# A change to a kernel

A Trainium2 kernel in Tile for eight cores. Each change is traced through the code before it is run; then its result is given, and at the end why.

## The inputs

From the reference program:

~~~python
D_MODEL = 2048
BATCH = 1
SEQ = 256
DEPTH = 1
CHUNK = 64
H_A = 8
DK_A = 128
DV_A = 128
D_A = H_A * DK_A
H_B = 8
DH_B = 128
D_B = H_B * DH_B
N_PAST_CHUNKS = 8
BAND = N_PAST_CHUNKS + 1
REL_FUTURE = CHUNK - 1
REL_PAST = 2 * CHUNK - 1
N_REL = REL_FUTURE + REL_PAST + 1
D_FF = -(-8 * D_MODEL // (3 * 256)) * 256
N_IN = 4 * D_A + 3 * D_B + 2 * D_MODEL
EPS = 1e-6
kernel_name = "hybrid_hgrn2_chunkattn_gated_block"
_drawn_inputs = setup_float32
def setup_float32(seed: int = 0) -> dict:
    key = jax.random.key(0)
    ks = jax.random.split(key, 16)
    f32 = jnp.float32
    def nrm(k, shape, scale):
        return jax.random.normal(k, shape, f32) * scale
    return {
        "x": nrm(ks[0], (BATCH, SEQ, D_MODEL), 1.0),
        "w_in": nrm(ks[1], (DEPTH, D_MODEL, N_IN), D_MODEL ** -0.5),
        "b_gate": nrm(ks[2], (DEPTH, 2 * D_MODEL), 0.02),
        "norm_mix": 1.0 + nrm(ks[3], (DEPTH, D_MODEL), 0.02),
        "norm_ffn": 1.0 + nrm(ks[4], (DEPTH, D_MODEL), 0.02),
        "hgrn_lb_logits": nrm(ks[5], (DEPTH + 1, D_A), 0.5),
        "hgrn_out_gain": 1.0 + nrm(ks[6], (DEPTH, D_A), 0.02),
        "q_gain": 1.0 + nrm(ks[7], (DEPTH, DH_B), 0.02),
        "k_gain": 1.0 + nrm(ks[8], (DEPTH, DH_B), 0.02),
        "rel_bias": nrm(ks[9], (DEPTH, H_B, N_REL), 0.1),
        "w_proj_a": nrm(ks[10], (DEPTH, D_A, D_MODEL), D_A ** -0.5),
        "w_proj_b": nrm(ks[11], (DEPTH, D_B, D_MODEL), D_B ** -0.5),
        "w_out": nrm(ks[12], (DEPTH, D_MODEL, D_MODEL), D_MODEL ** -0.5),
        "w_ffn_in": nrm(ks[13], (DEPTH, D_MODEL, 2 * D_FF), D_MODEL ** -0.5),
        "w_ffn_out": nrm(ks[14], (DEPTH, D_FF, D_MODEL), D_FF ** -0.5),
    }
def setup_float32(seed=0):
    import zlib
    import numpy as np
    out = dict(_drawn_inputs(seed))
    spreads = {}
    factors = {'b_gate': 8.0,
     'norm_mix': 5.508,
     'norm_ffn': 16.623,
     'hgrn_lb_logits': 2.881,
     'hgrn_out_gain': 7.943,
     'q_gain': 8.0,
     'k_gain': 8.0,
     'rel_bias': 24.472}
    for name, (base, spread) in spreads.items():
        noise = np.random.default_rng([zlib.crc32(name.encode()), seed]).standard_normal(out[name].shape)
        drawn = base * np.exp(spread * noise) if base else spread * noise
        out[name] = __import__('jax').numpy.asarray(drawn.astype(out[name].dtype))
    for name, factor in factors.items():
        out[name] = (out[name] * factor).astype(out[name].dtype)
    return out
def setup_inputs():
    return {k: jnp.asarray(v).astype(jnp.bfloat16) for k, v in setup_float32(0).items()}
~~~

## The kernel

This version passes the check below.

~~~python
import numpy as np
import ml_dtypes
from concourse import bass, mybir
ACT = mybir.ActivationFunctionType
OP = mybir.AluOpType
BF = mybir.dt.bfloat16
F32 = mybir.dt.float32
I32 = mybir.dt.int32
AX = mybir.AxisListType
GROUPS = [list(range(8))]
EIGHT = ("core_a", "core_b", "hbm")
EPS = 1e-6
D = 2048
KT = 16
FH = 704
SYNC = mybir.DependencyInfo(mybir.DependencyClass.Sync, mybir.DependencyReason.DATA)
LEVELS = (128, 64, 32, 16, 8, 4, 2, 1)
C_ID, C_J, C_MASK, C_BLK = 0, 128, 256, 448
def input_shard_spec():
    return {
        "norm_ffn": (None, EIGHT),
        "hgrn_lb_logits": (None, EIGHT),
        "hgrn_out_gain": (None, EIGHT),
        "rel_bias": (None, EIGHT, None),
        "w_proj_a": (None, None, EIGHT),
        "w_proj_b": (None, None, EIGHT),
        "w_out": (None, None, EIGHT),
        "w_ffn_out": (None, None, EIGHT),
    }
def _constants():
    c = np.zeros((128, 576), np.float32)
    c[:, C_ID : C_ID + 128] = np.eye(128)
    c[:, C_J : C_J + 128] = np.eye(128)[::-1]
    s = (np.arange(128) % 32)[:, None]
    t = np.arange(32)[None, :]
    for j, b in enumerate((16, 8, 4, 2, 1)):
        ok = (s // (2 * b) == t // (2 * b)) & (s % (2 * b) < b) & (t % (2 * b) >= b)
        c[:, C_MASK + 32 * j : C_MASK + 32 * j + 32] = ok
    c[:, C_MASK + 160 : C_MASK + 192] = s == t
    c[:, C_BLK : C_BLK + 128] = (np.arange(128)[:, None] // 32) == (np.arange(128)[None, :] // 32)
    return c.astype(ml_dtypes.bfloat16)
def kernel(tc, ins, outs):
    nc = tc.nc
    V, S, P, T, Q = nc.vector, nc.scalar, nc.gpsimd, nc.tensor, nc.sync
    out = outs[0]
    consts = nc.inline_tensor(_constants(), name="consts_tab")
    relx = nc.dram_tensor("relx", [384], BF)
    with (
        tc.sbuf_pool(name="sb", bufs=1) as sb,
        tc.psum_pool(name="psA", bufs=4) as psA,
        tc.psum_pool(name="psB", bufs=4) as psB,
        tc.manual_schedule(engines={mybir.EngineType.PE, mybir.EngineType.SP, mybir.EngineType.DVE, mybir.EngineType.Activation, mybir.EngineType.Pool}),
    ):
        def bank(pool=psA):
            return pool.tile([128, 512], F32, name="bank", tag="bank")
        def bankb():
            return bank(psB)
        def tl(shape, dt, name, tag=None):
            return sb.tile(shape, dt, name=name, tag=tag or name)
        cst = tl([128, 576], BF, "cst")
        zid = tl([128, 384], BF, "zid")
        ones = tl([128, 1], BF, "ones")
        ident = cst[:, C_ID : C_ID + 128]
        anti = cst[:, C_J : C_J + 128]
        mask = cst[:, C_MASK : C_MASK + 192]
        blk = cst[:, C_BLK : C_BLK + 128]
        w_fq = tl([128, 2, KT, 128], BF, "w_fq", "s_fq")
        w_qk = tl([128, KT, 256], BF, "w_qk", "s_b")
        w_v = tl([128, KT, 128], BF, "w_v")
        w_ig = tl([128, KT, 256], BF, "w_ig", "s_ig")
        w_g = tl([128, KT, 512], BF, "w_g", "s_g")
        w_pa = tl([128, 8, 256], BF, "w_pa")
        w_pb = tl([128, 8, 256], BF, "w_pb")
        w_o = tl([128, KT, 256], BF, "w_o")
        w_fhi = tl([128, KT, 2, 320], BF, "w_fhi")
        w_half = tl([128, KT, 2, 64], BF, "w_half", "s_half")
        w_flo = tl([128, KT, 2, 384], BF, "w_flo")
        x_own = tl([128, 2, 256], BF, "x_own")
        x_sb = tl([128, 2, D], BF, "x_sb", "s_x")
        hT = tl([128, KT, 256], BF, "hT", "s_h")
        rmix = tl([16, 128], BF, "rmix")
        rows = tl([16, 128], BF, "rows")
        gmix = tl([128, 16], F32, "gmix")
        cols = tl([128, 16], F32, "cols")
        onesf = tl([128, 256], F32, "onesf")
        mhalf = tl([128, 4], F32, "mhalf")
        V.memset(rows[:], 0.0)
        V.memset(mhalf[:], -0.5)
        V.memset(onesf[:], 1.0)
        V.memset(ones[:], 1.0)
        V.memset(zid[:], 0.0)
        def rpow(dst, src):
            P.tensor_tensor(dst, src, mhalf[:, 0 : src.shape[-1]], OP.pow)
        snd = [[tl([128, 8, 128], BF, f"snd{i}{h}") for h in range(2)] for i in range(2)]
        for t in snd:
            for h in range(2):
                V.memset(t[h][:], 0.0)
        order = []
        depth = [4]
        def load(dst, src, after=None):
            n = depth[0]
            i = Q.dma_start(out=dst, in_=src).ins
            for dep in ([order[-n].name] if len(order) >= n else []) + ([after.name] if after else []):
                tc.add_manual_dep(i, dep, SYNC, reason="load order")
            order.append(i)
            return i
        Q.dma_start(out=rmix[:], in_=ins["norm_mix"][0, :].rearrange("(k p) -> k p", p=128))
        Q.dma_start(out=cst[:, 0:128], in_=consts[:, 0:128])
        xv = ins["x"][0].rearrange("(h p) d -> p h d", p=128)
        for c in range(2):
            load(x_sb[:, :, 512 * c : 512 * c + 512], xv[:, :, 512 * c : 512 * c + 512])
        tc.keep_in_program_order(S.preload_act_table_set("exp_and_others"))
        P.dma_start(out=rows[6:8], in_=ins["hgrn_lb_logits"][:, :])
        P.dma_start(out=rows[8:9], in_=ins["q_gain"][:, :])
        P.dma_start(out=rows[9:10], in_=ins["k_gain"][:, :])
        P.dma_start(out=rows[0:2], in_=ins["norm_ffn"][0, :].rearrange("(k p) -> k p", p=128))
        pid_q = nc.sync.partition_id()
        pid_p = nc.gpsimd.partition_id()
        pid_s = nc.scalar.partition_id()
        pid_v = nc.vector.partition_id()
        rel_row = tl([1, 384], BF, "rel_row")
        gain_bc = tl([128, 128], BF, "gain_bc")
        for j in range(2):
            P.dma_start(
                out=rows[2 + 2 * j : 4 + 2 * j],
                in_=ins["b_gate"][0, bass.ds(pid_p * 256 + D * j, 256)].rearrange("(k p) -> k p", p=128),
            )
        P.dma_start(out=rel_row[:, 64:255], in_=ins["rel_bias"][0, :, :])
        P.dma_start(out=cst[:, 128:576], in_=consts[:, 128:576])
        P.dma_start(out=gain_bc[:], in_=ins["hgrn_out_gain"][0, :].partition_broadcast(128))
        wi = ins["w_in"][0].rearrange("(k p) n -> p k n", p=128)
        def load_x(c):
            load(x_sb[:, :, 512 * c : 512 * c + 512], xv[:, :, 512 * c : 512 * c + 512])
        def load_qk(ks):
            for k in ks:
                load(w_qk[:, k : k + 4], wi[:, k : k + 4, bass.ds(pid_q * 256 + 4096, 256)])
        def load_heads(dst, ty):
            for k in range(0, KT, 4):
                load(dst[:, k : k + 4], wi[:, k : k + 4, bass.ds(pid_q * 128 + 1024 * ty, 128)])
        def load_ig(ks, after=None):
            for k in ks:
                load(w_ig[:, k : k + 4], wi[:, k : k + 4, bass.ds(pid_q * 256 + 2048, 256)], after)
                after = None
        def load_gates(j, ks, after=None):
            for k in ks:
                load(
                    w_g[:, k : k + 4, 256 * j : 256 * j + 256],
                    wi[:, k : k + 4, bass.ds(pid_q * 256 + 7168 + D * j, 256)],
                    after,
                )
                after = None
        K4 = range(0, KT, 4)
        load_qk(K4[:1])
        load_x(2)
        load_x(3)
        load_qk(K4[1:])
        load_heads(w_fq[:, 0], 1)
        load_ig(K4[:2])
        def load_proj():
            for w, nm in ((w_pb, "w_proj_b"), (w_pa, "w_proj_a")):
                for k in range(0, 8, 4):
                    load(w[:, k : k + 4], ins[nm][0].rearrange("(k p) n -> p k n", p=128)[:, k : k + 4])
        def load_out(after):
            for k in range(0, KT, 4):
                load(w_o[:, k : k + 4], ins["w_out"][0].rearrange("(k p) n -> p k n", p=128)[:, k : k + 4], after if k == 0 else None)
        wf = ins["w_ffn_in"][0].rearrange("(r e p) n -> p e r n", e=2, p=128)
        def load_ffn(hi, ks, after):
            t, c0, w = (w_fhi, 384, 320) if hi else (w_flo, 0, 384)
            n = ks.step
            for k in ks:
                for u in range(2):
                    load(t[:, k : k + n, u], wf[:, k // 8, k % 8 : k % 8 + n, bass.ds(pid_q * FH + 5632 * u + c0, w)], after)
                    after = None
        def warm(n):
            p = bank()
            for _ in range(n):
                T.matmul(p[:, 0:384], zid[:, 0:128], zid[:], start=True, stop=True)
        warm(6)
        pc = bankb()
        T.matmul(pc[:, 0:16], rmix[:], ident[0:16, 0:16], start=True, stop=True)
        V.tensor_copy(gmix[:], pc[:, 0:16])
        warm(2)
        ss8 = tl([128, 2, 5], F32, "ss8")
        V.memset(ss8[:, :, 4:5], EPS)
        ss = tl([128, 2], F32, "ss")
        rstd = tl([128, 2], F32, "rstd")
        junk = tl([128, D], BF, "junk", "s_E")
        diag = tl([128, 256], F32, "diag")
        R = tl([128, 256], F32, "R")
        hbg = tl([128, 4], F32, "hbg")
        lb = tl([128, 8], F32, "lb")
        qk = tl([128, 1], F32, "qk")
        G = tl([128, 256], BF, "G")
        c1, c2, c4, nc4 = (lb[:, i : i + 1] for i in (2, 3, 4, 5))
        pqk = [bank() for _ in range(2)]
        def project_qk(ks):
            for k in ks:
                for h in range(2):
                    T.matmul(pqk[h][:, 0:256], hT[:, k, 128 * h : 128 * h + 128], w_qk[:, k], start=k == 0, stop=k == KT - 1)
        def transpose(c):
            for h in range(2):
                pt = bankb()
                for j in range(4):
                    k = 4 * c + j
                    T.matmul(pt[:, 128 * j : 128 * j + 128], x_sb[:, h, 128 * k : 128 * k + 128], ident, start=True, stop=True)
                hs = slice(128 * h, 128 * h + 128)
                V.tensor_tensor(
                    hT[:, 4 * c : 4 * c + 4, hs],
                    pt[:].rearrange("p (k t) -> p k t", k=4),
                    gmix[:, 4 * c : 4 * c + 4].unsqueeze(2).to_broadcast([128, 4, 128]),
                    OP.mult,
                )
            for h in range(2):
                S.activation(junk[:, 512 * c : 512 * c + 512], x_sb[:, h, 512 * c : 512 * c + 512], ACT.Square, scale=D**-0.5, accum_out=ss8[:, h, c : c + 1])
        transpose(0)
        transpose(1)
        project_qk(range(0, 4))
        transpose(2)
        transpose(3)
        project_qk(range(4, KT))
        V.reduce_sum(ss[:], ss8[:], axis=AX.X)
        V.tensor_copy(zid[:, 128:256], ident)
        trow = tl([1, 128], BF, "trow")
        srow = tl([1, 128], BF, "srow")
        V.memset(trow[:], 0.0)
        V.memset(trow[:, 0:64], 1.0)
        V.memset(srow[:], 0.0)
        V.memset(srow[:, 64:128], -1e30)
        V.tensor_copy(rel_row[:, 0:64], rel_row[:, 64:65].to_broadcast([1, 64]))
        V.tensor_copy(rel_row[:, 255:384], rel_row[:, 254:255].to_broadcast([1, 129]))
        rpow(rstd[:], ss[:])
        for h in range(2):
            V.tensor_scalar(diag[:, 128 * h : 128 * h + 128], ident, rstd[:, h : h + 1], None, OP.mult)
        P.dma_start(out=relx[:].rearrange("(o n) -> o n", o=1), in_=rel_row[:])
        def tables():
            T.matmul(pc[:, 16:32], rows[:], ident[0:16, 0:16], start=True, stop=True)
            V.tensor_copy(cols[:], pc[:, 16:32])
            V.tensor_tensor(lb[:, 0:1], cols[:, 7:8], cols[:, 6:7], OP.subtract)
            S.activation(lb[:, 0:1], lb[:, 0:1], ACT.Exp)
            V.tensor_tensor(qk[:], cols[:, 8:9], cols[:, 9:10], OP.mult)
            V.tensor_scalar(hbg[:], cols[:, 2:6], 0.5, None, OP.mult)
            V.tensor_scalar(lb[:, 0:1], lb[:, 0:1], 1.0, None, OP.add)
            V.tensor_scalar(qk[:], qk[:], 128.0**-0.5, None, OP.mult)
            V.reciprocal(lb[:, 1:2], lb[:, 0:1])
            V.tensor_scalar(lb[:, 2:3], lb[:, 1:2], 0.5, 0.5, OP.mult, OP.add)
            V.tensor_scalar(lb[:, 3:4], lb[:, 1:2], -0.5, 0.5, OP.mult, OP.add)
            V.tensor_scalar(lb[:, 4:5], lb[:, 1:2], -0.25, 0.25, OP.mult, OP.add)
            V.tensor_scalar(lb[:, 5:6], lb[:, 1:2], 0.25, -0.25, OP.mult, OP.add)
        def scale_rows():
            pR = bankb()
            for h in range(2):
                w = slice(128 * h, 128 * h + 128)
                T.matmul(pR[:, w], onesf[:, 0:128], diag[:, w], start=True, stop=True)
            S.copy(R[:], pR[:, 0:256])
        xf = tl([128, 256], F32, "xf")
        th = tl([128, 256], F32, "th")
        thq = tl([128, 256], F32, "thq")
        lf = tl([128, 256], F32, "lf")
        b = tl([128, 256], F32, "b")
        k_ = tl([128, 256], BF, "k_")
        q_ = tl([128, 256], BF, "q_")
        d = tl([128, 8, 256], F32, "d", "s_x")
        E_ = tl([128, 8, 256], BF, "E", "s_E")
        qke = tl([128, 16, 256], BF, "qke", "s_qk")
        qe, ke = qke[:, 0:8], qke[:, 8:16]
        natB = tl([128, 2, 256], BF, "natB")
        natI = tl([128, 2, 256], BF, "natI")
        natV = tl([128, 256], BF, "natV")
        xq = tl([128, 256], F32, "xq")
        def sides(ap, B):
            v = ap.rearrange("p (n w) -> p n w", w=2 * B)
            return v[:, :, 0:B], v[:, :, B : 2 * B]
        def level_diff(ls, p1, p2):
            for l in ls:
                B = LEVELS[l]
                bl, br = sides(b[:], B)
                dl, dr = sides(d[:, l], B)
                mid = bl[:, :, B - 1 : B].to_broadcast([128, 128 // B, B])
                (P if B in p1 else V).tensor_tensor(dl, mid, bl, OP.subtract)
                (P if B in p2 else V).tensor_tensor(dr, br, mid, OP.subtract)
        def level_mult(l0, l1):
            n = l1 - l0
            V.tensor_tensor(ke[:, l0:l1], E_[:, l0:l1], k_[:].unsqueeze(1).to_broadcast([128, n, 256]), OP.mult)
            V.tensor_tensor(qe[:, l0:l1], E_[:, l0:l1], q_[:].unsqueeze(1).to_broadcast([128, n, 256]), OP.mult)
        def project(w):
            p = [bank() for _ in range(2)]
            n = w.shape[-1]
            for k in range(KT):
                for h in range(2):
                    T.matmul(p[h][:, 0:n], hT[:, k, 128 * h : 128 * h + 128], w[:, k], start=k == 0, stop=k == KT - 1)
                if k % 4 == 3 and k < KT - 1:
                    yield
            result["nat"] = p
        def hgrn_front():
            V.tensor_tensor(xf[:], pf[:, 0:256], R[:], OP.mult)
            S.activation(th[:], xf[:], ACT.Tanh, scale=0.5)
            S.preload_act_table_set("natural_log_exp_and_others")
            S.activation(lf[:], th[:], ACT.Ln, bias=c1, scale=c2)
            S.preload_act_table_set("exp_and_others")
            V.tensor_scalar(k_[:], th[:], nc4, c4, OP.mult, OP.add)
        def hgrn_scan():
            V.tensor_tensor_scan(b[:], onesf[:], lf[:], 0.0, OP.mult, OP.add)
            level_diff(range(0, 3), (32,), (32,))
        def hgrn_q():
            V.tensor_tensor(xq[:], pq[:, 0:256], R[:], OP.mult)
            S.activation(thq[:], xq[:], ACT.Tanh, scale=0.5)
        def hgrn_exp(l0, l1):
            S.activation(E_[:, l0:l1], d[:, l0:l1], ACT.Exp)
        def hgrn_mid():
            for l, B in enumerate(LEVELS[:3]):
                el, er = sides(E_[:, l], B)
                V.tensor_tensor(sides(ke[:, l], B)[0], el, sides(k_[:], B)[0], OP.mult)
                V.tensor_tensor(sides(qe[:, l], B)[1], er, sides(q_[:], B)[1], OP.mult)
            level_mult(3, 6)
        anchors = {}
        kk = tl([128, 4, 129], F32, "kk")
        V.memset(kk[:, :, 128:129], EPS)
        result = {}
        def attention():
            s4 = tl([128, 4], F32, "s4")
            r4 = tl([128, 4], F32, "r4")
            nb = natB[:].rearrange("p z (h c) -> p (z h) c", h=2)
            V.scalar_tensor_tensor(kk[:, :, 0:128], nb, 1.0 / 128, nb, OP.mult, OP.mult)
            V.reduce_sum(s4[:], kk[:], axis=AX.X)
            rpow(r4[:], s4[:])
            yield
            qn = tl([128, 4, 128], BF, "qn")
            pt = bankb()
            for c in (2, 3, 0, 1):
                V.tensor_scalar(qn[:, c], natB[:, c // 2, 128 * (c % 2) : 128 * (c % 2) + 128], r4[:, c : c + 1], None, OP.mult)
            for c in (2, 3, 0, 1):
                T.matmul(pt[:, 128 * c : 128 * c + 128], qn[:, c], ident, start=True, stop=True)
            yield
            qT = tl([128, 256], BF, "qT")
            kT = tl([128, 256], BF, "kT")
            S.copy(kT[:], pt[:, 256:512])
            S.activation(qT[:], pt[:, 0:256], ACT.Copy, scale=qk[:])
            yield
            sc = bankb()
            for h, j in ((0, 0), (1, 0), (1, 1)):
                o = sc[:, 128 * (h + j) : 128 * (h + j) + 128]
                T.matmul(o, G[:, 0:128] if j == h else G[:, 128:256], anti, start=True, stop=False)
                if j == h:
                    T.matmul(o, trow[:], srow[:], start=False, stop=False)
                T.matmul(o, qT[:, 128 * h : 128 * h + 128], kT[:, 128 * j : 128 * j + 128], start=False, stop=True)
            yield
            mx = tl([128, 2], F32, "mx")
            sm = tl([128, 2], F32, "sm")
            pr = [tl([128, 128 + 128 * h], BF, f"pr{h}") for h in range(2)]
            ws = [slice(0, 128), slice(128, 384)]
            for h in range(2):
                V.reduce_max(mx[:, h : h + 1], sc[:, ws[h]], axis=AX.X)
            V.tensor_scalar(mx[:], mx[:], -1.0, None, OP.mult)
            for h in range(2):
                S.activation(pr[h][:], sc[:, ws[h]], ACT.Exp, bias=mx[:, h : h + 1], accum_out=sm[:, h : h + 1])
            yield
            V.reciprocal(sm[:], sm[:])
            for h in range(2):
                V.tensor_scalar(pr[h][:], pr[h][:], sm[:, h : h + 1], None, OP.mult)
            pp = bankb()
            for c in range(3):
                T.matmul(pp[:, 128 * c : 128 * c + 128], pr[0][:] if c == 0 else pr[1][:, 128 * c - 128 : 128 * c], ident, start=True, stop=True)
            pT = tl([128, 384], BF, "pT")
            S.copy(pT[:], pp[:, 0:384])
            yield
            po = bankb()
            T.matmul(po[:, 0:128], natV[:, 0:128], pT[:, 0:128], start=True, stop=True)
            T.matmul(po[:, 128:256], natV[:, 0:128], pT[:, 128:256], start=True, stop=False)
            T.matmul(po[:, 128:256], natV[:, 128:256], pT[:, 256:384], start=False, stop=True)
            ys = tl([128, 256], BF, "ysB")
            S.activation(ys[:], po[:, 0:256], ACT.Copy, scale=0.5)
            gather(yB[:], ys[:])
        sc_a = bankb()
        V.memset(sc_a[:, 0:256], 0.0)
        def hgrn_scores():
            sc = sc_a
            sd = bankb()
            T.matmul(sc[:, 256:384], ke[:, 0, 0:128], qe[:, 0, 128:256], start=True, stop=True)
            for h in range(2):
                t0 = 128 * h
                T.matmul(sc[0:64, t0 + 64 : t0 + 128], ke[:, 1, t0 : t0 + 64], qe[:, 1, t0 + 64 : t0 + 128], start=True, stop=True)
                for m in range(2):
                    s0 = t0 + 64 * m
                    T.matmul(sc[64 * m : 64 * m + 32, s0 + 32 : s0 + 64], ke[:, 2, s0 : s0 + 32], qe[:, 2, s0 + 32 : s0 + 64], start=True, stop=True)
            for h in range(2):
                for m in range(4):
                    w = slice(128 * h + 32 * m, 128 * h + 32 * m + 32)
                    for j in range(6):
                        kk = ke[:, 3 + j, w] if j < 5 else k_[:, w]
                        qq = qe[:, 3 + j, w] if j < 5 else q_[:, w]
                        c = 192 * h + 32 * j
                        T.matmul(sd[32 * m : 32 * m + 32, c : c + 32], kk, qq, start=True, stop=True)
            xT = tl([128, 128], BF, "xT")
            S.copy(xT[:], sc[:, 256:384])
            yield
            mk = tl([128, 2, 6, 32], F32, "mk")
            V.tensor_tensor(
                mk[:],
                sd[:, 0:384].rearrange("p (h j t) -> p h j t", h=2, j=6),
                mask.rearrange("p (j t) -> p j t", j=6).unsqueeze(1).to_broadcast([128, 2, 6, 32]),
                OP.mult,
            )
            red = tl([128, 2, 32], F32, "red")
            V.reduce_sum(red[:], mk[:].rearrange("p h j t -> p h t j"), axis=AX.X)
            yield
            ex = tl([128, 2, 4, 32], F32, "ex")
            for h in range(2):
                V.tensor_tensor(ex[:, h], red[:, h].unsqueeze(1).to_broadcast([128, 4, 32]), blk.rearrange("p (m t) -> p m t", m=4), OP.mult)
            sT = tl([128, 2, 128], BF, "sT")
            V.tensor_tensor(sT[:], ex[:].rearrange("p h m t -> p h (m t)"), sc[:, 0:256].rearrange("p (h t) -> p h t", h=2), OP.add)
            result["xT"], result["sT"] = xT, sT
        def hgrn_out():
            xT, sT = result["xT"], result["sT"]
            po = po_a
            T.matmul(po[:, 0:128], sT[:, 0], natI[:, 0, 0:128], start=True, stop=True)
            T.matmul(po[:, 256:384], xT[:], natI[:, 0, 0:128], start=True, stop=False)
            T.matmul(po[:, 256:384], sT[:, 1], natI[:, 0, 128:256], start=False, stop=True)
            so = tl([128, 4], F32, "so")
            jk = tl([128, 129], BF, "jk2")
            ya = tl([128, 2, 128], BF, "ya")
            for h in range(2):
                S.activation(jk[:], po[:, 256 * h : 256 * h + 129], ACT.Square, scale=128**-0.5, accum_out=so[:, h : h + 1])
            rpow(so[:, 2:4], so[:, 0:2])
            yield
            gg = result["gg"]
            py = bankb()
            for h in range(2):
                V.scalar_tensor_tensor(ya[:, h], po[:, 256 * h : 256 * h + 128], so[:, 2 + h : 3 + h], gg[:, h], OP.mult, OP.mult)
                T.matmul(py[:, 128 * h : 128 * h + 128], ya[:, h], ident, start=True, stop=True)
            for h in range(2):
                ys = tl([128, 128], BF, f"ysA{h}")
                S.activation(ys[:], py[:, 128 * h : 128 * h + 128], ACT.Copy, scale=0.25)
                gather(yA[:, :, 128 * h : 128 * h + 128], ys[:])
        def gate_a():
            gg = tl([128, 2, 128], F32, "gg")
            gv = natI[:, 1].rearrange("p (h c) -> p h c", h=2)
            S.activation(gg[:], gv, ACT.Tanh, scale=0.5)
            V.scalar_tensor_tensor(gg[:], gg[:], 1.0, gv, OP.add, OP.mult)
            V.tensor_tensor(gg[:], gg[:], gain_bc[:].unsqueeze(1).to_broadcast([128, 2, 128]), OP.mult)
            result["gg"] = gg
        eg = tl([128, 4, 256], F32, "eg")
        pgs = {}
        def gate_mm(c, part):
            if part == 0:
                pgs[c] = bank()
            for k in range(8 * part, 8 * part + 8):
                T.matmul(pgs[c][:, 0:256], w_g[:, k, 128 * c : 128 * c + 128], hT[:, k], start=k == 0, stop=k == KT - 1)
        def gate_ev(c):
            xg = tl([128, 256], F32, f"xg{c}", ("xf", "th")[c % 2])
            V.tensor_tensor(xg[:], pgs[c][:, 0:256], R[:], OP.mult)
            S.activation(eg[:, c], xg[:], ACT.Tanh, bias=hbg[:, c : c + 1], scale=0.5)
        def run(gen, n):
            for _ in range(n):
                next(gen, None)
        rcv = [tl([128, 2, 8, 128], BF, "rcv_qk", "s_half"), tl([128, 2, 8, 128], BF, "rcv_ig", "s_y")]
        pig = project(w_ig)
        att, scores = attention(), hgrn_scores()
        with tc.collective(replica_groups=GROUPS, shared_outs=[t[:, h] for t in rcv for h in range(2)], sems=4) as cc0:
            sems0 = list(cc0.sems)
            def swap(i, p):
                pv = [t[:, 0:256].rearrange("p (a c) -> p a c", a=2) for t in p]
                S.activation(snd[i][0][:, bass.ds((pid_s % 4) * 2, 2)], pv[0], ACT.Copy, scale=rstd[:, 0:1])
                anchors[f"s{i}"] = V.tensor_scalar(snd[i][1][:, bass.ds((pid_v % 4) * 2, 2)], pv[1], rstd[:, 1:2], None, OP.mult).ins
                for h in range(2):
                    sem = sems0.pop(0)
                    inc = cc0.remote_dma_broadcast_einops(rcv[i][:, h], snd[i][h][:], remote_sem=sem, rearrange="R p S f -> S p R f")
                    cc0.wait_inc(sem, inc, acquire=[rcv[i][:, h]])
            def unpack(i, dst):
                for z in range(2):
                    V.tensor_copy(
                        dst[:, z].rearrange("p (h o f) -> p h o f", h=2, o=1),
                        rcv[i][:].rearrange("p h (z s) f -> p h z s f", z=2)[:, :, z, bass.ds(pid_v // 2, 1)],
                    )
            swap(0, pqk)
            P.tensor_copy(x_own[:], x_sb[:, :, bass.ds(pid_p * 256, 256)])
            P.dma_start(out=G[:], in_=bass.AP(relx, 0, [[1, 128], [1, 256]]))
            load_ig(K4[2:], anchors["s0"])
            load_heads(w_fq[:, 1], 0)
            load_heads(w_v, 6)
            load_gates(0, K4)
            tables()
            pf = bank()
            for k in range(KT):
                T.matmul(pf[:, 0:256], w_fq[:, 0, k], hT[:, k], start=k == 0, stop=k == KT - 1)
                if k == 7:
                    scale_rows()
            hgrn_front()
            unpack(0, natB)
            run(att, 1)
            hgrn_scan()
            run(pig, 3)
            run(att, 1)
            run(pig, 1)
            run(att, 1)
            swap(1, result["nat"])
            load_gates(1, K4)
            load_proj()
            load_out(None)
            hgrn_exp(0, 3)
            level_diff(range(3, 8), (16, 4), (8, 2))
            pq = bank()
            for k in range(KT):
                T.matmul(pq[:, 0:256], w_fq[:, 1, k], hT[:, k], start=k == 0, stop=k == KT - 1)
                if k == 7:
                    run(att, 1)
            run(att, 1)
            hgrn_exp(3, 6)
            hgrn_q()
            hgrn_exp(6, 8)
            pv = [bank() for _ in range(2)]
            for k in range(KT):
                for h in range(2):
                    T.matmul(pv[h][:, 0:128], hT[:, k, 128 * h : 128 * h + 128], w_v[:, k], start=k == 0, stop=k == KT - 1)
                if k == 7:
                    run(att, 1)
            for h in range(2):
                S.activation(natV[:, 128 * h : 128 * h + 128], pv[h][:, 0:128], ACT.Copy, scale=rstd[:, h : h + 1])
            V.scalar_tensor_tensor(q_[:], thq[:], 1.0, xq[:], OP.add, OP.mult)
            hgrn_mid()
            level_mult(6, 8)
            gate_mm(0, 0)
            run(scores, 1)
            unpack(1, natI)
            run(scores, 1)
            gate_mm(0, 1)
            gate_mm(1, 0)
            run(scores, 1)
            gate_mm(1, 1)
        po_a = bankb()
        for h in range(2):
            V.memset(po_a[:, 256 * h + 128 : 256 * h + 129], (EPS * 128) ** 0.5)
        yA = tl([128, 8, 256], BF, "yA", "s_y")
        yB = tl([128, 8, 256], BF, "yB", "s_yB")
        mAll = [tl([128, 2, 8, 128], BF, f"mAll{h}", ("s_E", "s_x")[h]) for h in range(2)]
        gAll = tl([128, 2, 8, 256], BF, "gAll", "s_qk")
        sAll = tl([8, 256], F32, "sAll")
        x1b = [tl([128, 2, 128], BF, f"x1b{h}") for h in range(2)]
        def proj(h, c):
            w = slice(128 * h, 128 * h + 128)
            pm = bank()
            for i, wt, y in ((1, w_pb, yB), (0, w_pa, yA)):
                o = pm[:, 128 * i : 128 * i + 128]
                for k in range(8):
                    T.matmul(o, wt[:, k, 128 * c : 128 * c + 128], y[:, k, w], start=k == 0, stop=k == 7)
            m2 = tl([128, 2, 128], F32, f"m2{c}")
            V.scalar_tensor_tensor(m2[:], eg[:, c::2, w], 1.0, pm[:, 0:256].rearrange("p (i t) -> p i t", i=2), OP.add, OP.mult)
            ms = tl([128, 128], BF, f"ms{h}{c}")
            anchors[f"m{h}{c}"] = V.tensor_tensor(ms[:], m2[:, 0], m2[:, 1], OP.add).ins
            return ms
        w2lo = tl([128, 8, 3, 256], BF, "w2lo", "s_b")
        w2hi = tl([128, 8, 2, 256], BF, "w2hi", "s_fq")
        w2h = tl([128, 4, 256], BF, "w2h", "s_ig")
        shared = [yB[:], sAll[:], yA[:, :, 0:128], yA[:, :, 128:256]]
        shared += [m[:, c] for m in mAll for c in range(2)]
        shared += [gAll[:, c, :, 128 * h : 128 * h + 128] for h in range(2) for c in range(2)]
        with tc.collective(replica_groups=GROUPS, shared_outs=shared, sems=12) as cc:
            sems = list(cc.sems)
            def gather(dst, src, pat="R p f -> S p R f"):
                sem = sems.pop(0)
                inc = cc.remote_dma_broadcast_einops(dst, src, remote_sem=sem, repeat=pat)
                cc.wait_inc(sem, inc, acquire=[dst])
            PAT3 = "R p c f -> S p R c f"
            out_a = hgrn_out()
            run(att, 1)
            run(out_a, 1)
            gate_a()
            gate_mm(2, 0)
            gate_ev(0)
            gate_ev(1)
            gate_mm(2, 1)
            run(out_a, 1)
            gate_ev(2)
            gate_mm(3, 0)
            gate_mm(3, 1)
            gate_ev(3)
            load_ffn(True, K4[:1], None)
            for h in range(2):
                for c in range(2):
                    gather(mAll[h][:, c], proj(h, c)[:])
            load_ffn(True, K4[1:2], anchors["m01"])
            def wout(h):
                gx = tl([128, 2, 128], BF, f"gx{h}")
                px = []
                for e in range(2):
                    px.append(bank())
                    o = px[e][:, 0:128]
                    T.matmul(o, x_own[:, h, 128 * e : 128 * e + 128], ident, start=True, stop=False)
                    for c in range(2):
                        for r in range(8):
                            T.matmul(o, w_o[:, 2 * r + c, 128 * e : 128 * e + 128], mAll[h][:, c, r], start=False, stop=c * r == 7)
                    anchors[f"g{h}"] = V.tensor_scalar(gx[:, e], o, cols[:, e : e + 1], None, OP.mult).ins
                    gather(gAll[:, e, :, 128 * h : 128 * h + 128], gx[:, e])
                return px
            def norm_out(h, px):
                sq = tl([128, 2, 128], BF, f"sq{h}")
                for e in range(2):
                    S.activation(sq[:, e], px[e][:, 0:128], ACT.Square)
                    V.tensor_copy(x1b[h][:, e], px[e][:, 0:128])
                for e in range(2):
                    T.matmul(pq[0:1, 128 * h : 128 * h + 128], ones[:, 0:1], sq[:, e], start=e == 0, stop=e == 1)
            pxs = [wout(h) for h in range(2)]
            pq = bankb()
            for h in range(2):
                norm_out(h, pxs[h])
            sr = tl([1, 256], F32, "sr")
            S.copy(sr[:], pq[0:1, 0:256])
            gather(sAll[:], sr[:], "R p f -> S (R p) f")
            load_ffn(True, K4[2:], anchors["g1"])
            load_ffn(False, K4, None)
            w2d = ins["w_ffn_out"][0].rearrange("(r f) n -> r f n", r=8)
            for f in range(2):
                for q in range(0, 8, 4):
                    load(w2hi[:, q : q + 4, f], w2d[q : q + 4, 384 + 128 * f : 512 + 128 * f].rearrange("r p n -> p r n"))
            for q in range(2):
                load(w2h[64 * q : 64 * q + 64], w2d.rearrange("(a z) f n -> z f a n", z=2)[q, 640:704])
            for f in range(3):
                for q in range(0, 8, 4):
                    load(w2lo[:, q : q + 4, f], w2d[q : q + 4, 128 * f : 128 + 128 * f].rearrange("r p n -> p r n"))
        aHi = tl([128, 8, 2, 256], BF, "aHi", "s_h")
        aLo = tl([128, 8, 3, 256], BF, "aLo", "s_g")
        aH = tl([128, 8, 256], BF, "aH", "s_y")
        fAll = [tl([128, 8, 256], BF, f"fAll{i}", t) for i, t in enumerate(("s_x", "s_yB"))]
        shared2 = [aH[0:64], aHi[:], aLo[:, :, 0:2], aLo[:, :, 2], fAll[0][:], fAll[1][:, :, 0:128], fAll[1][:, :, 128:256]]
        with tc.collective(replica_groups=GROUPS, shared_outs=shared2, sems=7) as cc:
            sems = list(cc.sems)
            rb = tl([128, 256], F32, "rb")
            s2 = tl([128, 4], F32, "s2")
            diag2 = tl([128, 256], F32, "diag2", "diag")
            def scale_a():
                pq = bankb()
                for h in range(2):
                    T.matmul(pq[:, h : h + 1], sAll[:, 128 * h : 128 * h + 128], onesf[0:8, 0:1], start=True, stop=True)
                V.tensor_scalar(s2[:, 0:2], pq[:, 0:2], 1.0 / D, EPS, OP.mult, OP.add)
                rpow(s2[:, 2:4], s2[:, 0:2])
                for h in range(2):
                    V.tensor_scalar(diag2[:, 128 * h : 128 * h + 128], ident, s2[:, 2 + h : 3 + h], None, OP.mult)
            def scale_b():
                pb = bankb()
                T.matmul(pb[:, 0:256], onesf[:, 0:128], diag2[:], start=True, stop=True)
                S.copy(rb[:], pb[:, 0:256])
            def ffn_hi():
                pg = [[bank(), bank()], [bank(), bank()], [bankb(), None]]
                for k in range(0, KT, 2):
                    S.copy(w_half[:, k : k + 2], w_fhi[:, k : k + 2, :, 256:320])
                for k in range(KT):
                    if k == 6:
                        scale_a()
                    if k == 13:
                        scale_b()
                    for j in range(3):
                        for u in range(2):
                            if j < 2:
                                w = w_fhi[:, k, u, 128 * j : 128 * j + 128]
                            elif u == 0:
                                w = w_half[:, k].rearrange("p u c -> p (u c)")
                            else:
                                continue
                            T.matmul(pg[j][u][:, 0:256], w, gAll[:, k // 8, k % 8], start=k == 0, stop=k == KT - 1)
                return pg
            def ffn_lo(j):
                pgu = [bankb(), bankb()] if j % 2 == 0 else [bank(), bank()]
                for u in range(2):
                    for k in range(KT):
                        T.matmul(pgu[u][:, 0:256], w_flo[:, k, u, 128 * j : 128 * j + 128], gAll[:, k // 8, k % 8], start=k == 0, stop=k == KT - 1)
                return pgu
            def glu(dst, gv, uv, n):
                z = tl([128, 256], F32, "z")
                V.tensor_tensor(z[0:n], gv, rb[0:n], OP.mult)
                ez = tl([128, 256], F32, "ez")
                S.activation(ez[0:n], z[0:n], ACT.Tanh, scale=0.5)
                zu = tl([128, 256], F32, "zu")
                V.scalar_tensor_tensor(zu[0:n], uv, 0.5, rb[0:n], OP.mult, OP.mult)
                V.tensor_tensor(zu[0:n], zu[0:n], z[0:n], OP.mult)
                V.scalar_tensor_tensor(dst, ez[0:n], 1.0, zu[0:n], OP.add, OP.mult)
            pg = ffn_hi()
            tH = pg[2][0]
            u5 = tl([64, 256], F32, "u5")
            S.copy(u5[:], tH[64:128, 0:256])
            actH = tl([64, 256], BF, "actH")
            glu(actH[:], tH[0:64, 0:256], u5[:], 64)
            gather(aH[0:64], actH[:])
            actHi = tl([128, 2, 256], BF, "actHi")
            actLo = tl([128, 3, 256], BF, "actLo")
            lo = [ffn_lo(0)]
            for j in range(2):
                glu(actHi[:, j], pg[j][0][:, 0:256], pg[j][1][:, 0:256], 128)
            gather(aHi[:], actHi[:], PAT3)
            for j in range(3):
                if j < 2:
                    lo.append(ffn_lo(j + 1))
                glu(actLo[:, j], lo[j][0][:, 0:256], lo[j][1][:, 0:256], 128)
                if j == 0:
                    V.tensor_copy(aH[64:128, 0:8:2], aH[0:64, 1:8:2])
                if j == 1:
                    gather(aLo[:, :, 0:2], actLo[:, 0:2], PAT3)
            gather(aLo[:, :, 2], actLo[:, 2])
            done = 0
            for h, c0, n in ((0, 0, 256), (1, 0, 128), (1, 128, 128)):
                po = bank()
                cs = slice(c0, c0 + n)
                ts = slice(128 * h, 128 * h + 128)
                for a in range(4):
                    T.matmul(po[:, 0:n], aH[:, 2 * a, ts], w2h[:, a, cs], start=a == 0, stop=False)
                for i in range(2):
                    for r in range(8):
                        T.matmul(po[:, 0:n], aHi[:, r, i, ts], w2hi[:, r, i, cs], start=False, stop=False)
                for j in range(3):
                    for r in range(8):
                        T.matmul(po[:, 0:n], aLo[:, r, j, ts], w2lo[:, r, j, cs], start=False, stop=False)
                for e in range(2):
                    z0 = 128 - 128 * e + c0
                    T.matmul(po[:, 0:n], x1b[h][:, e], zid[:, z0 : z0 + n], start=False, stop=e == 1)
                f = tl([128, n], BF, f"f{done}")
                S.copy(f[:], po[:, 0:n])
                gather(fAll[h][:, :, cs], f[:])
                if c0 + n == 256:
                    Q.dma_start(out=out[0, ts, :], in_=fAll[h][:].rearrange("p r c -> p (r c)"))
                done += 1
~~~

## The check

Each version is built for the chip and then run in the instruction-level simulator with its race detector on. The run must end, and the outputs must be finite and agree with the reference within bounds. A version can fail by a data race, a semaphore race, a deadlock, NaN or inf, wrong values, a read of memory that it has not written, or a refusal by the build. The simulator fills memory that was never written with NaN and refuses most reads of bytes that still belong to an earlier tile. Tile gives a tile its slot at its first write; tiles of one tag take their slots in the order in which the code first writes them, while other ready work may be reordered; a deadlock over slots is found when the kernel is built.

## Change 1, to the kernel above

~~~diff
--- before.py
+++ after.py
@@ -92,9 +92,8 @@
         def rpow(dst, src):
             P.tensor_tensor(dst, src, mhalf[:, 0 : src.shape[-1]], OP.pow)
         snd = [[tl([128, 8, 128], BF, f"snd{i}{h}") for h in range(2)] for i in range(2)]
-        for t in snd:
-            for h in range(2):
-                V.memset(t[h][:], 0.0)
+        for h in range(2):
+            V.memset(snd[0][h][:], 0.0)
         order = []
         depth = [4]
         def load(dst, src, after=None):
@@ -104,10 +103,10 @@
                 tc.add_manual_dep(i, dep, SYNC, reason="load order")
             order.append(i)
             return i
-        Q.dma_start(out=rmix[:], in_=ins["norm_mix"][0, :].rearrange("(k p) -> k p", p=128))
-        Q.dma_start(out=cst[:, 0:128], in_=consts[:, 0:128])
+        P.dma_start(out=rmix[:], in_=ins["norm_mix"][0, :].rearrange("(k p) -> k p", p=128))
+        P.dma_start(out=cst[:, 0:128], in_=consts[:, 0:128])
         xv = ins["x"][0].rearrange("(h p) d -> p h d", p=128)
-        for c in range(2):
+        for c in range(4):
             load(x_sb[:, :, 512 * c : 512 * c + 512], xv[:, :, 512 * c : 512 * c + 512])
         tc.keep_in_program_order(S.preload_act_table_set("exp_and_others"))
         P.dma_start(out=rows[6:8], in_=ins["hgrn_lb_logits"][:, :])
@@ -129,8 +128,6 @@
         P.dma_start(out=cst[:, 128:576], in_=consts[:, 128:576])
         P.dma_start(out=gain_bc[:], in_=ins["hgrn_out_gain"][0, :].partition_broadcast(128))
         wi = ins["w_in"][0].rearrange("(k p) n -> p k n", p=128)
-        def load_x(c):
-            load(x_sb[:, :, 512 * c : 512 * c + 512], xv[:, :, 512 * c : 512 * c + 512])
         def load_qk(ks):
             for k in ks:
                 load(w_qk[:, k : k + 4], wi[:, k : k + 4, bass.ds(pid_q * 256 + 4096, 256)])
@@ -150,12 +147,11 @@
                 )
                 after = None
         K4 = range(0, KT, 4)
-        load_qk(K4[:1])
-        load_x(2)
-        load_x(3)
-        load_qk(K4[1:])
         load_heads(w_fq[:, 0], 1)
-        load_ig(K4[:2])
+        load_qk(K4)
+        load_heads(w_fq[:, 1], 0)
+        for h in range(2):
+            P.memset(snd[1][h][:], 0.0)
         def load_proj():
             for w, nm in ((w_pb, "w_proj_b"), (w_pa, "w_proj_a")):
                 for k in range(0, 8, 4):
@@ -212,12 +208,19 @@
                 )
             for h in range(2):
                 S.activation(junk[:, 512 * c : 512 * c + 512], x_sb[:, h, 512 * c : 512 * c + 512], ACT.Square, scale=D**-0.5, accum_out=ss8[:, h, c : c + 1])
+        def project_f(ks):
+            for k in ks:
+                T.matmul(pf[:, 0:256], w_fq[:, 0, k], hT[:, k], start=k == 0, stop=k == KT - 1)
+        pf = bank()
         transpose(0)
+        warm(2)
         transpose(1)
-        project_qk(range(0, 4))
+        warm(2)
+        project_f(range(0, 4))
         transpose(2)
+        project_f(range(4, 8))
         transpose(3)
-        project_qk(range(4, KT))
+        project_f(range(8, KT))
         V.reduce_sum(ss[:], ss8[:], axis=AX.X)
         V.tensor_copy(zid[:, 128:256], ident)
         trow = tl([1, 128], BF, "trow")
@@ -278,10 +281,9 @@
                 mid = bl[:, :, B - 1 : B].to_broadcast([128, 128 // B, B])
                 (P if B in p1 else V).tensor_tensor(dl, mid, bl, OP.subtract)
                 (P if B in p2 else V).tensor_tensor(dr, br, mid, OP.subtract)
-        def level_mult(l0, l1):
+        def level_mult(dst, src, l0, l1):
             n = l1 - l0
-            V.tensor_tensor(ke[:, l0:l1], E_[:, l0:l1], k_[:].unsqueeze(1).to_broadcast([128, n, 256]), OP.mult)
-            V.tensor_tensor(qe[:, l0:l1], E_[:, l0:l1], q_[:].unsqueeze(1).to_broadcast([128, n, 256]), OP.mult)
+            V.tensor_tensor(dst[:, l0:l1], E_[:, l0:l1], src[:].unsqueeze(1).to_broadcast([128, n, 256]), OP.mult)
         def project(w):
             p = [bank() for _ in range(2)]
             n = w.shape[-1]
@@ -300,18 +302,14 @@
             V.tensor_scalar(k_[:], th[:], nc4, c4, OP.mult, OP.add)
         def hgrn_scan():
             V.tensor_tensor_scan(b[:], onesf[:], lf[:], 0.0, OP.mult, OP.add)
-            level_diff(range(0, 3), (32,), (32,))
         def hgrn_q():
             V.tensor_tensor(xq[:], pq[:, 0:256], R[:], OP.mult)
             S.activation(thq[:], xq[:], ACT.Tanh, scale=0.5)
         def hgrn_exp(l0, l1):
             S.activation(E_[:, l0:l1], d[:, l0:l1], ACT.Exp)
-        def hgrn_mid():
+        def side_mult(dst, src, s):
             for l, B in enumerate(LEVELS[:3]):
-                el, er = sides(E_[:, l], B)
-                V.tensor_tensor(sides(ke[:, l], B)[0], el, sides(k_[:], B)[0], OP.mult)
-                V.tensor_tensor(sides(qe[:, l], B)[1], er, sides(q_[:], B)[1], OP.mult)
-            level_mult(3, 6)
+                V.tensor_tensor(sides(dst[:, l], B)[s], sides(E_[:, l], B)[s], sides(src[:], B)[s], OP.mult)
         anchors = {}
         kk = tl([128, 4, 129], F32, "kk")
         V.memset(kk[:, :, 128:129], EPS)
@@ -321,6 +319,7 @@
             r4 = tl([128, 4], F32, "r4")
             nb = natB[:].rearrange("p z (h c) -> p (z h) c", h=2)
             V.scalar_tensor_tensor(kk[:, :, 0:128], nb, 1.0 / 128, nb, OP.mult, OP.mult)
+            yield
             V.reduce_sum(s4[:], kk[:], axis=AX.X)
             rpow(r4[:], s4[:])
             yield
@@ -367,9 +366,10 @@
             T.matmul(po[:, 0:128], natV[:, 0:128], pT[:, 0:128], start=True, stop=True)
             T.matmul(po[:, 128:256], natV[:, 0:128], pT[:, 128:256], start=True, stop=False)
             T.matmul(po[:, 128:256], natV[:, 128:256], pT[:, 256:384], start=False, stop=True)
-            ys = tl([128, 256], BF, "ysB")
-            S.activation(ys[:], po[:, 0:256], ACT.Copy, scale=0.5)
-            gather(yB[:], ys[:])
+            for h in range(2):
+                ys = tl([128, 128], BF, f"ysB{h}")
+                S.activation(ys[:], po[:, 128 * h : 128 * h + 128], ACT.Copy, scale=0.5)
+                gather(yB[:, :, 128 * h : 128 * h + 128], ys[:])
         sc_a = bankb()
         V.memset(sc_a[:, 0:256], 0.0)
         def hgrn_scores():
@@ -429,7 +429,7 @@
                 T.matmul(py[:, 128 * h : 128 * h + 128], ya[:, h], ident, start=True, stop=True)
             for h in range(2):
                 ys = tl([128, 128], BF, f"ysA{h}")
-                S.activation(ys[:], py[:, 128 * h : 128 * h + 128], ACT.Copy, scale=0.25)
+                anchors["ya"] = S.activation(ys[:], py[:, 128 * h : 128 * h + 128], ACT.Copy, scale=0.25).ins
                 gather(yA[:, :, 128 * h : 128 * h + 128], ys[:])
         def gate_a():
             gg = tl([128, 2, 128], F32, "gg")
@@ -471,61 +471,51 @@
                         dst[:, z].rearrange("p (h o f) -> p h o f", h=2, o=1),
                         rcv[i][:].rearrange("p h (z s) f -> p h z s f", z=2)[:, :, z, bass.ds(pid_v // 2, 1)],
                     )
+            P.tensor_copy(x_own[:], x_sb[:, :, bass.ds(pid_p * 256, 256)])
+            tables()
+            project_qk(range(0, 4))
+            scale_rows()
+            project_qk(range(4, KT))
+            hgrn_front()
+            hgrn_scan()
             swap(0, pqk)
-            P.tensor_copy(x_own[:], x_sb[:, :, bass.ds(pid_p * 256, 256)])
+            load_ig(K4, anchors["s0"])
+            load_gates(0, K4)
+            load_heads(w_v, 6)
+            level_diff(range(0, 3), (32,), (32,))
+            level_diff(range(3, 8), (16, 4), (8, 2))
             P.dma_start(out=G[:], in_=bass.AP(relx, 0, [[1, 128], [1, 256]]))
-            load_ig(K4[2:], anchors["s0"])
-            load_heads(w_fq[:, 1], 0)
-            load_heads(w_v, 6)
-            load_gates(0, K4)
-            tables()
-            pf = bank()
+            hgrn_exp(0, 3)
+            pq = bank()
             for k in range(KT):
-                T.matmul(pf[:, 0:256], w_fq[:, 0, k], hT[:, k], start=k == 0, stop=k == KT - 1)
-                if k == 7:
-                    scale_rows()
-            hgrn_front()
+                T.matmul(pq[:, 0:256], w_fq[:, 1, k], hT[:, k], start=k == 0, stop=k == KT - 1)
+            hgrn_exp(3, 6)
+            hgrn_q()
+            hgrn_exp(6, 8)
+            side_mult(ke, k_, 0)
             unpack(0, natB)
             run(att, 1)
-            hgrn_scan()
-            run(pig, 3)
-            run(att, 1)
-            run(pig, 1)
-            run(att, 1)
+            V.scalar_tensor_tensor(q_[:], thq[:], 1.0, xq[:], OP.add, OP.mult)
+            level_mult(ke, k_, 3, 6)
+            side_mult(qe, q_, 1)
+            level_mult(qe, q_, 3, 6)
+            level_mult(ke, k_, 6, 8)
+            level_mult(qe, q_, 6, 8)
+            run(pig, 4)
             swap(1, result["nat"])
             load_gates(1, K4)
             load_proj()
-            load_out(None)
-            hgrn_exp(0, 3)
-            level_diff(range(3, 8), (16, 4), (8, 2))
-            pq = bank()
-            for k in range(KT):
-                T.matmul(pq[:, 0:256], w_fq[:, 1, k], hT[:, k], start=k == 0, stop=k == KT - 1)
-                if k == 7:
-                    run(att, 1)
             run(att, 1)
-            hgrn_exp(3, 6)
-            hgrn_q()
-            hgrn_exp(6, 8)
-            pv = [bank() for _ in range(2)]
-            for k in range(KT):
-                for h in range(2):
-                    T.matmul(pv[h][:, 0:128], hT[:, k, 128 * h : 128 * h + 128], w_v[:, k], start=k == 0, stop=k == KT - 1)
-                if k == 7:
-                    run(att, 1)
-            for h in range(2):
-                S.activation(natV[:, 128 * h : 128 * h + 128], pv[h][:, 0:128], ACT.Copy, scale=rstd[:, h : h + 1])
-            V.scalar_tensor_tensor(q_[:], thq[:], 1.0, xq[:], OP.add, OP.mult)
-            hgrn_mid()
-            level_mult(6, 8)
+            run(scores, 1)
+            run(att, 1)
             gate_mm(0, 0)
+            run(att, 1)
+            run(scores, 1)
+            run(att, 1)
+            gate_mm(0, 1)
             run(scores, 1)
             unpack(1, natI)
-            run(scores, 1)
-            gate_mm(0, 1)
-            gate_mm(1, 0)
-            run(scores, 1)
-            gate_mm(1, 1)
+            run(att, 1)
         po_a = bankb()
         for h in range(2):
             V.memset(po_a[:, 256 * h + 128 : 256 * h + 129], (EPS * 128) ** 0.5)
@@ -538,7 +528,7 @@
         def proj(h, c):
             w = slice(128 * h, 128 * h + 128)
             pm = bank()
-            for i, wt, y in ((1, w_pb, yB), (0, w_pa, yA)):
+            for i, wt, y in ((0, w_pa, yA), (1, w_pb, yB)):
                 o = pm[:, 128 * i : 128 * i + 128]
                 for k in range(8):
                     T.matmul(o, wt[:, k, 128 * c : 128 * c + 128], y[:, k, w], start=k == 0, stop=k == 7)
@@ -550,10 +540,10 @@
         w2lo = tl([128, 8, 3, 256], BF, "w2lo", "s_b")
         w2hi = tl([128, 8, 2, 256], BF, "w2hi", "s_fq")
         w2h = tl([128, 4, 256], BF, "w2h", "s_ig")
-        shared = [yB[:], sAll[:], yA[:, :, 0:128], yA[:, :, 128:256]]
+        shared = [sAll[:]] + [y[:, :, 128 * h : 128 * h + 128] for y in (yA, yB) for h in range(2)]
         shared += [m[:, c] for m in mAll for c in range(2)]
         shared += [gAll[:, c, :, 128 * h : 128 * h + 128] for h in range(2) for c in range(2)]
-        with tc.collective(replica_groups=GROUPS, shared_outs=shared, sems=12) as cc:
+        with tc.collective(replica_groups=GROUPS, shared_outs=shared, sems=13) as cc:
             sems = list(cc.sems)
             def gather(dst, src, pat="R p f -> S p R f"):
                 sem = sems.pop(0)
@@ -561,14 +551,25 @@
                 cc.wait_inc(sem, inc, acquire=[dst])
             PAT3 = "R p c f -> S p R c f"
             out_a = hgrn_out()
-            run(att, 1)
             run(out_a, 1)
             gate_a()
+            gate_mm(1, 0)
+            run(att, 1)
+            gate_mm(1, 1)
+            pv = [bank() for _ in range(2)]
+            for k in range(KT):
+                for h in range(2):
+                    T.matmul(pv[h][:, 0:128], hT[:, k, 128 * h : 128 * h + 128], w_v[:, k], start=k == 0, stop=k == KT - 1)
+                if k == 7:
+                    run(out_a, 1)
+            for h in range(2):
+                S.activation(natV[:, 128 * h : 128 * h + 128], pv[h][:, 0:128], ACT.Copy, scale=rstd[:, h : h + 1])
+            load_out(anchors["ya"])
             gate_mm(2, 0)
+            run(att, 1)
             gate_ev(0)
             gate_ev(1)
             gate_mm(2, 1)
-            run(out_a, 1)
             gate_ev(2)
             gate_mm(3, 0)
             gate_mm(3, 1)
~~~

### Trace

1. The hunks in order.
 - `snd[0]` keeps its V memset. `snd[1]` gets `P.memset` later on.
 - `rmix` and `cst[:, 0:128]` load from the P queue. All four `x_sb` chunks load first.
 - Load order on Q becomes `w_fq[:, 0]`, `w_qk`, `w_fq[:, 1]`. The early `w_ig` loads go.
 - `project_f` accumulates into `pf` between the transposes, with two more `warm(2)` calls (tag `bank`, psA).
 - `level_mult` and `side_mult` take dst and src. `level_diff(range(0, 3), ...)` leaves `hgrn_scan`.
 - `attention` gains a yield. `ysB` becomes two tiles with two gathers into halves of `yB`.
 - `anchors["ya"]` is new.
 - The body of cc0 is reordered. `w_v` products, gate 1 and the tail of attention go to cc.
 - `proj` takes A before B. `shared` is rebuilt and `sems=13`.

2. `snd[1]`: who writes it before it is sent? `P.memset(snd[1][h][:], 0.0)` stands right after the loads. `swap(1)` later writes the slice `(pid % 4) * 2` through S and V and then broadcasts. Both are accesses to tracked tiles, so Tile orders the memset, the write and the send. All 8 blocks are written.

3. `rmix` and `cst` on P: both are plain SBUF loads with no cast and no transpose. The Trainium skill's DMA page gives the gpsimd path plain copies and keeps only the transpose for SP/ACT, so they are legal. Their readers (`pc` matmul, `ident`) depend on the tiles, not on a queue.

4. Order of `project_f`. `transpose(0)` and `transpose(1)` write hT k=0..7, then k=0..3 is used. `transpose(2)` writes 8..11, then 4..7 is used. `transpose(3)` writes 12..15, then 8..15 is used. `start` is at k=0 and `stop` at k=15, each k appearing once. `pf` owns its bank, so no other `start` clears its bits in between; the transposes go to psB and all `warm` matmuls stand before the first `project_f`.

5. psA slots (4), by first write. Four warm tiles come first, all released after their matmuls. Then `pf`, `pqk[0]`, `pqk[1]`, `pq` make 4. By program order `pf` is last read in `hgrn_front` and `pqk` in `swap(0)`, before `pq` is written. `run(pig, 4)` needs two banks: `pf` and `pqk` are done. `pq` ends at `hgrn_q`, also before. `swap(1)` reads the pig pair, then `gate_mm(0, 0)` takes one.
 In cc: `pgs[0]`, `pgs[1]`, `pv[0]`, `pv[1]` are live, exactly 4. Does `gate_mm(2, 0)` need a fifth, given that `gate_ev(0)` comes after it? The two `natV` activations precede `gate_mm(2, 0)` and free both `pv` banks. `pgs[3]` follows `gate_ev(0)` to `gate_ev(2)`. No tile waits for a release later in the program.

6. psB (4). `pc` lives until `tables()` copies it; `sc_a` is memset before cc0. `pR` is the third at most. Then `sc_a` + `sd` + attention's `pt` = 3; `pt` ends at segment 4 and `sd` at scores segment 2; `sc` at segment 5 makes two. `sc_a` ends at scores segment 3, and `sc` is last read by the Exp of segment 6. `po_a` follows, with `pp`, `py`, `po` one after another. Within four.

7. Generator counts. Attention has 7 yields, so 8 segments. Calls: after `unpack(0)` (1), after `load_proj` (2), after `run(scores, 1)` (3), after `gate_mm(0, 0)` (4), after the second scores run (5), after `unpack(1)` (6), after `gate_mm(1, 0)` (7), after `gate_mm(2, 0)` (8). Segment 8 reads `natV`, written just before, and calls `gather`, by then defined.
 `scores` has two yields and three runs, so `result["sT"]` exists before `hgrn_out`. `out_a` has one yield and two runs; the second, at k == 7 of the `pv` loop, reads `result["gg"]`, set by `gate_a()` earlier. `pig` yields at k=3, 7, 11, and the fourth call sets `result["nat"]`.

8. New order in cc0, read before write? `tables()` fills `lb` before `hgrn_front`. `scale_rows()` fills `R` from `diag`, built before cc0. `hgrn_scan` writes `b` ahead of both `level_diff` calls, which write all eight levels of `d` on both sides. `d` reuses tag `s_x` of `x_sb`: the last reader, `P.tensor_copy(x_own[:], ...)`, now stands at the head of cc0, so the slot is released. `hgrn_exp(0, 3)`, (3, 6), (6, 8) come after. `E` reuses `junk`, finished with the squares.

9. The multiplies. `side_mult(ke, k_, 0)` is the old left half, `side_mult(qe, q_, 1)` the old right half. `level_mult` runs 3..6 and 6..8 for each of `ke` and `qe`, so levels 3 to 7 are covered. `q_` is written between `hgrn_q` and the first `qe` product. Scores read ke side 0 and qe side 1 of levels 0 to 2 only, as written. Same values.

10. Can Q block for ever? `load_ig(K4, anchors["s0"])` waits for V in `swap(0)`. That needs `pqk` (loads `w_qk`), `rstd`, and on V before it `hgrn_front` (loads `w_fq[:, 0]`); all are ahead on Q. `load_out(anchors["ya"])` waits for the S activation in `out_a`. It needs `w_ig`, gates 0 and half of the `w_v` products; those loads stand earlier on Q. Gates 1 and the projections also precede it. The readers of `w_o` come later, in `wout`. No cycle.

11. Semaphores. cc0: two swaps by two halves, 4 of 4. cc: yA 2, yB 2, mAll 4, gAll 4, sAll 1 = 13, matching `sems=13`, and `shared` lists 1 + 4 + 4 + 4 = 13 regions. Each gather pops its own semaphore and acquires its own region. The gather order is the same on every core.

12. Shared bytes at cc entry. `yA` lies on `rcv_ig`, whose last read is `unpack(1)` in cc0. `mAll` lies on `E`/`d` and `gAll` on `qke`; their last readers (multiplies, exps, first scores segment) also stand in cc0. The parts moved into cc touch `natV`, `w_v`, `hT`, `pr`, none of them shared in cc. `hT` and `w_g`, reused in the last collective, finish with `gate_mm(3, 1)`. How the collective signals readiness is not printed; no reader of an old tile has moved past it.

13. `proj`: both groups lie in one bank, one after the other. The second `start` clears bits, not data, per the Trainium skill's PSUM page, so the finished A sum stays. Column 128*i still matches `eg[:, c::2]`. `ysB0`+`ysB1` take the same data bytes as before.

14. Weighing: no fault found. The riskiest new access is `gate_mm(2, 0)` needing a psA bank with gates 0 and 1 not yet evacuated; the `natV` activations ahead of it close that. Forecast: the version should pass.

Verdict before the run: it passes the check (chance of passing: 88 in 100).

### Result

The version passed the check.

## Why change 1 passed

A near version deadlocked:

~~~text
concourse.bass_interp.DeadlockException: Deadlock detected!
Tile d_305 (needed by I-396, InstTensorTensor from kernel.py::282) is waiting for a slot of tag 's_x' of pool 'sb' (bufs=1); all of that tag's slots are held by x_sb_120.
If the tiles on a line above must be live at the same time, raise bufs= for their tag or give some of them another tag.
Core 0, ins I-397, InstTensorTensor from kernel.py::283 deadlocked waiting for instruction I-396, InstTensorTensor from kernel.py::282 to start in instruction I-397
Core 0, ins I-398, InstTensorTensor from kernel.py::282 deadlocked waiting for instruction I-397, InstTensorTensor from kernel.py::283 to start in instruction I-398
[cut]
~~~

From that version to this one:

~~~diff
--- before.py
+++ after.py
@@ -472,4 +472,5 @@
                         rcv[i][:].rearrange("p h (z s) f -> p h z s f", z=2)[:, :, z, bass.ds(pid_v // 2, 1)],
                     )
+            P.tensor_copy(x_own[:], x_sb[:, :, bass.ds(pid_p * 256, 256)])
             tables()
             project_qk(range(0, 4))
@@ -501,5 +502,4 @@
             level_mult(ke, k_, 6, 8)
             level_mult(qe, q_, 6, 8)
-            P.tensor_copy(x_own[:], x_sb[:, :, bass.ds(pid_p * 256, 256)])
             run(pig, 4)
             swap(1, result["nat"])
~~~

The easiest break is the slot of tag `s_x`, which has one buffer (`bufs=1`). Both `x_sb` and `d` carry that tag, so `d` gets no slot until the last access to `x_sb` is done. That access is `P.tensor_copy(x_own[:], x_sb[:, :, bass.ds(pid_p * 256, 256)])`. In this version it stands at the head of cc0, ahead of both `level_diff` calls, the first writers of `d`.

The near version had the same copy after `level_mult(qe, q_, 6, 8)`. Its message says `d_305`, needed by I-396, waits for tag `s_x`, held by `x_sb_120`. I-396 is likely the first subtraction of `level_diff(range(0, 3), (32,), (32,))`. Pool itself writes `d` there (B = 32) and in the next call (B = 16, 8, 4, 2). With Pool under `manual_schedule`, those writes stand ahead of the copy, so the copy that frees the slot waits behind writes that need it.

The deciding rule, slots shared by tag and held until the accessors finish, comes from Tile's behaviour and is confirmed by the message. The starting kernel was protected by the same copy right after `swap(0, pqk)`, before its later `level_diff(range(0, 3), ...)`.

The trace in hindsight. The forecast was right. Step 8 decided it: it named `s_x`, the copy as last reader of `x_sb`, and its place before `d` is written, which is what the near run shows to matter. Step 14 ranked another place riskiest, the psA banks at `gate_mm(2, 0)`; that also holds, with `pgs[0]`, `pgs[1]` and two `pv` banks making 4. Recounted: attention 8 segments and 8 runs, semaphores 4 and 13, shared regions 13. Step 12 left the collective's readiness signal open as not printed; the pass settles it for the simulator's schedule. A chip run: not run.

To carry over. When a change reorders a manually scheduled kernel, check for each tag with one buffer that the last reader of the old tile stands before the first writer of the new one, above all when both run on the same engine.
